# A change to a kernel

A Trainium2 kernel in Tile for eight cores. Each change is traced through the code before it is run; then its result is given, and at the end why.

## The inputs

From the reference program:

~~~python
D_MODEL = 1024
BATCH = 1
SEQ = 512
DEPTH = 1
N_HEADS = 8
HEAD_DIM = 64
ATT_WIDTH = N_HEADS * HEAD_DIM
LRU_WIDTH = 1024
LRU_BLOCKS = 8
LRU_BLOCK_DIM = LRU_WIDTH // LRU_BLOCKS
LRU_C = 8.0
CONV_WIDTH = 4
IN_PROJ = 3 * ATT_WIDTH + 2 * LRU_WIDTH
PL_DIM = 256
N_EXPERTS = 32
TOP_K = 4
D_EXPERT = 1024
SWIGLU_LIMIT = 7.0
SWIGLU_ALPHA = 1.702
Q_BLOCK = 128
MOE_BLOCK = 128
EPS = 1e-6
kernel_name = "hybrid_stickbreak_rglru_moe_block"
~~~

The reference program's inputs, by name, type and shape, before any split over the cores:

~~~text
x: bfloat16 [1, 512, 1024]
p: bfloat16 [1, 1, 512, 256]
norm_mix_g: bfloat16 [1, 1024]
w_in: bfloat16 [1, 1024, 3584]
conv_w: bfloat16 [1, 4, 1024]
conv_b: bfloat16 [1, 1024]
lru_wa: bfloat16 [1, 8, 128, 128]
lru_ba: bfloat16 [1, 1024]
lru_wx: bfloat16 [1, 8, 128, 128]
lru_bx: bfloat16 [1, 1024]
lru_lambda: bfloat16 [1, 1024]
w_att_out: bfloat16 [1, 512, 1024]
w_lru_out: bfloat16 [1, 1024, 1024]
w_merge: bfloat16 [1, 1024, 2048]
b_merge: bfloat16 [1, 2048]
w_out: bfloat16 [1, 1024, 1024]
norm_moe_g: bfloat16 [1, 1024]
w_router: bfloat16 [1, 1024, 32]
b_router: bfloat16 [1, 32]
w_gate_up: bfloat16 [1, 32, 1024, 2048]
b_gate_up: bfloat16 [1, 32, 2048]
w_down: bfloat16 [1, 32, 1024, 1024]
b_down: bfloat16 [1, 32, 1024]
norm_pl_g: bfloat16 [1, 1024]
w_pl_gate: bfloat16 [1, 1024, 1024]
b_pl_gate: bfloat16 [1, 1024]
w_pl_proj: bfloat16 [1, 256, 1024]
norm_pl_post_g: bfloat16 [1, 1024]
norm_final_g: bfloat16 [1024]
~~~

## The kernel

This version passes the check below.

~~~python
import contextlib
import concourse.bass as bass
import concourse.tile as tile
from concourse import mybir
ALL = ("core_a", "core_b", "hbm")
F16 = mybir.dt.float16
F32 = mybir.dt.float32
I32 = mybir.dt.int32
BF = mybir.dt.bfloat16
ACT = mybir.ActivationFunctionType
ALU = mybir.AluOpType
ENG = mybir.EngineType
P = 128
S = 512
D = 1024
CAP = 128
EPS = 1e-6
GROUPS = [list(range(8))]
NW = 11
def input_shard_spec():
    return {
        "conv_w": (None, None, ALL),
        "conv_b": (None, ALL),
        "lru_wa": (None, ALL, None, None),
        "lru_ba": (None, ALL),
        "lru_wx": (None, ALL, None, None),
        "lru_bx": (None, ALL),
        "lru_lambda": (None, ALL),
        "w_out": (None, ALL, None),
        "w_gate_up": (None, ALL, None, None),
        "b_gate_up": (None, ALL, None),
        "w_down": (None, ALL, None, None),
        "b_down": (None, ALL, None),
        "p": (None, None, ALL, None),
    }
def kernel(tc: tile.TileContext, ins: dict, outs: list) -> None:
    nc = tc.nc
    pid = nc.partition_id()
    ins = {k: h[tuple(slice(None) for _ in h.shape)] for k, h in ins.items()}
    outs = [h[tuple(slice(None) for _ in h.shape)] for h in outs]
    v, a, g, t = nc.vector, nc.scalar, nc.gpsimd, nc.tensor
    def all_gather(out_ap, in_ap, pattern, sizes=None):
        with tc.collective(replica_groups=GROUPS, shared_outs=[out_ap], sems=1) as cc:
            (recv,) = cc.sems
            inc = cc.remote_dma_broadcast_einops(out_ap, in_ap, remote_sem=recv, repeat=pattern, sizes=sizes)
            cc.wait_inc(recv, inc, acquire=[out_ap])
    def token_reduce_scatter(out, src, produce, parts):
        w = 4 // parts
        for i in range(parts):
            produce(range(w * i, w * i + w))
            o, x = out[16 * w * i:16 * w * (i + 1), :], src[:, w * i:w * i + w, :]
            with tc.collective(replica_groups=GROUPS, shared_outs=[o], shared_ins=[x], sems=1) as cc:
                inc = cc.remote_dma_broadcast_einops(o, x, remote_sem=cc.sems[0], reduce="R (S p) n f -> S (n p) f", op=ALU.add, sizes={"n": w})
                cc.wait_inc(cc.sems[0], inc, acquire=[o], acquire_for_writing=[x])
    with contextlib.ExitStack() as stack:
        const = stack.enter_context(tc.sbuf_pool(name="const", bufs=1))
        wexp = stack.enter_context(tc.sbuf_pool(name="wexp", bufs=1))
        ps = stack.enter_context(tc.psum_pool(name="ps", bufs=1))
        late = stack.enter_context(tc.sbuf_pool(name="late", bufs=1))
        pre_cm = tc.sbuf_pool(name="pre", bufs=1)
        pre = pre_cm.__enter__()
        def bank(dt=F32):
            return ps.tile([P, 2048 // mybir.dt.size(dt)], dt, tag="bank", bufs=8, name="bank")
        def warm(rhs, lhsT, n):
            o = bank()
            for _ in range(n):
                t.matmul(o[0:lhsT.shape[1], :], lhsT, rhs, start=True, stop=True)
        def after(*prior):
            st = contextlib.ExitStack()
            for p in prior:
                st.enter_context(tc.issue_after(p.ins))
            return st
        def act_tables(name, *prior):
            with after(*prior):
                return a.preload_act_table_set(name)
        chunks = [0]
        def chunk(shape=(P, 8, 512), dt=BF, name="w"):
            if name == "w":
                chunks[0] += 1
            if name.startswith("x") or NW < chunks[0] <= NW + 3:
                w = wexp.tile(list(shape), dt, tag="w3", bufs=3, name=name)
                return w
            return wexp.tile(list(shape), dt, tag="w", bufs=NW, name=name)
        xt = chunk((P, 4, D), BF, "xt")
        xr = ins["x"][0].rearrange("(n p) f -> p n f", p=P)
        for n in range(4):
            nc.sync.dma_start(out=xt[:, n, :], in_=xr[:, n, :])
        xs = chunk((P, 4, D), F16, "xs")
        xT = chunk((P, 8, S), F16, "xT")
        vr1 = pre.tile([18, P], BF, name="vr1")
        vr2 = pre.tile([112, P], BF, name="vr2")
        nc.sync.dma_start(out=vr1[0:8, :], in_=ins["norm_mix_g"][0].rearrange("(r c) -> r c", c=P))
        nc.scalar.dma_start(out=vr1[8:12, :], in_=ins["conv_w"][0])
        nc.scalar.dma_start(out=vr1[12:13, :], in_=ins["conv_b"])
        nc.scalar.dma_start(out=vr1[13:14, :], in_=ins["lru_ba"])
        bm = ins["b_merge"].rearrange("o (t r c) -> (o t) r c", t=2, c=P)
        nc.gpsimd.dma_start(out=vr1[14:15, :], in_=ins["lru_bx"])
        nc.gpsimd.dma_start(out=vr1[15:16, :], in_=ins["lru_lambda"])
        nc.gpsimd.dma_start(out=vr1[16:18, :], in_=bm[:, bass.ds(pid, 1), :].rearrange("t r c -> t (r c)"))
        ident = const.tile([P, P], F16, name="ident")
        identb = const.tile([P, P], BF, name="identb")
        ones = const.tile([P, P], F16, name="ones")
        negones = const.tile([P, P], F16, name="negones")
        negtri = const.tile([P, P], F16, name="negtri")
        trist = const.tile([P, P], F16, name="trist")
        iota1 = const.tile([P, CAP], F16, name="iota1")
        iota_f = const.tile([P, CAP], F32, name="iota_f")
        kc = const.tile([P, 4], F32, name="kc")
        g.memset(ones[:], 1.0)
        g.memset(kc[:, 0:1], -0.5)
        g.memset(kc[:, 1:2], 1e-18)
        g.affine_select(out=ident[:], in_=ones[:], compare_op=ALU.is_equal, fill=0.0, base=0, pattern=[[-1, P]], channel_multiplier=1)
        v.tensor_copy(identb[:], ident[:])
        mhalf = kc[:, 0:1]
        zt = const.tile([P, 512], F16, name="zt")
        v.memset(zt[:], 0.0)
        warm(zt[:], zt[:, 0:P], 15)
        win = ins["w_in"][0].rearrange("(k p) c -> p k c", p=P)
        wmg = ins["w_merge"][0].rearrange("(k p) c -> p k c", p=P)
        Wu = pre.tile([P, 8, P], BF, name="Wu")
        Wqk = pre.tile([P, 8, P], BF, name="Wqk")
        Wv = pre.tile([P, 8, 64], BF, name="Wv")
        Wg = pre.tile([P, 8, P], BF, name="Wg")
        Wma = pre.tile([P, 8, P], BF, name="Wma")
        Wml = pre.tile([P, 8, P], BF, name="Wml")
        Wa = pre.tile([P, P], BF, name="Wa")
        Wx = pre.tile([P, P], BF, name="Wx")
        Wao = pre.tile([P, 4, P], BF, name="Wao")
        Wlo = pre.tile([P, 8, P], BF, name="Wlo")
        Wo = pre.tile([P, D], BF, name="Wo")
        nc.sync.dma_start(out=Wu[:], in_=win[:, :, bass.ds(pid * 128 + 1536, 128)])
        nc.sync.dma_start(out=Wqk[:, :, 0:64], in_=win[:, :, bass.ds(pid * 64, 64)])
        nc.sync.dma_start(out=Wqk[:, :, 64:128], in_=win[:, :, bass.ds(pid * 64 + 512, 64)])
        nc.sync.dma_start(out=Wa[:], in_=ins["lru_wa"][0, 0])
        nc.sync.dma_start(out=Wx[:], in_=ins["lru_wx"][0, 0])
        nc.sync.dma_start(out=Wg[:], in_=win[:, :, bass.ds(pid * 128 + 2560, 128)])
        nc.sync.dma_start(out=Wv[:], in_=win[:, :, bass.ds(pid * 64 + 1024, 64)])
        nc.sync.dma_start(out=Wma[:], in_=wmg[:, :, bass.ds(pid * 128, 128)])
        nc.sync.dma_start(out=Wml[:], in_=wmg[:, :, bass.ds(pid * 128 + 1024, 128)])
        V = late.tile([P, 130], F32, name="V")
        vps = bank(BF)
        t.transpose(vps[:, 0:18], vr1[:], identb[0:18, 0:18])
        v.tensor_copy(V[:, 0:18], vps[:, 0:18])
        HB = late.tile([P, 4], F32, name="HB")
        v.tensor_scalar(HB[:, 0:2], V[:, 13:15], 0.5, None, ALU.mult)
        v.tensor_scalar(HB[:, 2:4], V[:, 16:18], 0.5, None, ALU.mult)
        ssq = pre.tile([P, 4], F32, name="ssq")
        rst = pre.tile([P, 4], F32, name="rst")
        tps = [bank(F16) for _ in range(4)]
        for n in range(4):
            if n % 2:
                a.activation(xs[:, n, :], xt[:, n, :], ACT.Square, accum_out=ssq[:, n:n + 1])
            else:
                v.scalar_tensor_tensor(xs[:, n, :], xt[:, n, :], 1.0, xt[:, n, :], ALU.mult, ALU.mult, accum_out=ssq[:, n:n + 1])
            v.tensor_scalar(rst[:, n:n + 1], ssq[:, n:n + 1], 1.0 / D, EPS, ALU.mult, ALU.add)
            lastpow = g.tensor_tensor(rst[:, n:n + 1], rst[:, n:n + 1], mhalf, ALU.pow)
            v.tensor_scalar(xs[:, n, :], xt[:, n, :], rst[:, n:n + 1], None, ALU.mult)
            for k in range(8):
                t.transpose(tps[k // 2][:, (k % 2) * 512 + n * P:(k % 2) * 512 + (n + 1) * P], xs[:, n, k * P:(k + 1) * P], ident[:])
        c2 = late.tile([P, 2], F32, name="c2")
        a.activation(c2[:, 1:2], V[:, 15:16], ACT.Softplus, scale=-1.0)
        v.tensor_scalar(c2[:, 0:1], c2[:, 1:2], 4.0, None, ALU.mult)
        v.tensor_scalar(c2[:, 1:2], c2[:, 1:2], -4.0, None, ALU.mult)
        for k in range(8):
            src = tps[k // 2][:, (k % 2) * 512:(k % 2) * 512 + 512]
            if k % 2:
                a.activation(xT[:, k, :], src, ACT.Copy, scale=V[:, k:k + 1])
            else:
                v.tensor_scalar(xT[:, k, :], src, V[:, k:k + 1], None, ALU.mult)
        wao = ins["w_att_out"][0].rearrange("(R m p) c -> R p m c", R=8, p=16)
        wlo = ins["w_lru_out"][0].rearrange("(R m p) c -> R p m c", R=8, p=16)
        xown = late.tile([64, D], BF, name="xown")
        wr = late.tile([P, 8, 32], BF, name="wr")
        brt = late.tile([64, 32], BF, name="brt")
        bpg = late.tile([1, D], BF, name="bpg")
        pt = late.tile([64, 256], BF, name="pt")
        gfin = late.tile([64, D], BF, name="gfin")
        plg = late.tile([64, D], F16, name="plg")
        fs = late.tile([64, 12], F32, name="fs")
        with tc.issue_after(lastpow.ins):
            for m in range(8):
                nc.gpsimd.dma_start(out=Wlo[:, m, :], in_=wlo[:, :, m, bass.ds(pid * 128, 128)])
            for m in range(4):
                nc.gpsimd.dma_start(out=Wao[:, m, :], in_=wao[:, :, m, bass.ds(pid * 128, 128)])
        g.memset(negones[:], -1.0)
        g.affine_select(out=negtri[:], in_=negones[:], compare_op=ALU.is_ge, fill=0.0, base=0, pattern=[[-1, P]], channel_multiplier=1)
        g.affine_select(out=trist[:], in_=ones[:], compare_op=ALU.is_gt, fill=0.0, base=0, pattern=[[1, P]], channel_multiplier=-1)
        g.iota(iota_f[:], pattern=[[1, CAP]], base=1, channel_multiplier=0, allow_small_or_imprecise_dtypes=True)
        g.tensor_copy(iota1[:], iota_f[:])
        nc.sync.dma_start(out=Wo[:], in_=ins["w_out"][0])
        gt = late.tile([P, 8, CAP], F16, name="gt")
        ut = late.tile([P, 8, CAP], F16, name="ut")
        yTs = [late.tile([P, 8, CAP], F16, name=f"yT{i}") for i in range(2)]
        for w in (gt, ut, *yTs):
            g.memset(w[:], 0.0)
        own = pre.tile([64, 3 * S], F16, name="own")
        gat = late.tile([P, 4, 3 * S], F16, name="gat", tag="gat")
        e2r = late.tile([64, D], F16, name="e2r")
        pay = late.tile([64, 1056], F16, name="pay")
        X = late.tile([P, 4, 3 * S], F16, name="X", tag="gat")
        Wgu = {}
        Wdn = {}
        held = {}
        def load_half(h):
            n, u = h // 2, h % 2
            e, part = n // 6, n % 6
            if u == 0:
                held[n] = chunk()
            w = held[n]
            k = slice(4 * u, 4 * u + 4)
            if 9 <= h < 32:
                dep = own[0:1, 2 * S - 1:3 * S:S] if h < 15 else (e2[0:1, 3, 511:1023:511] if h < 20 else pay[0:1, 1054:1056])
                g.tensor_copy(w[0:1, 0, u * 256:u * 256 + 2] if part < 4 else w[0:1, 4 * u, 0:2], dep)
            if part < 4:
                src = ins["w_gate_up"][0, e].rearrange("(k p) (u c) -> p k u c", p=P, u=2)[:, :, u, part * 256:(part + 1) * 256]
                nc.sync.dma_start(out=w[:, :, u * 256:(u + 1) * 256], in_=src)
                Wgu[e, part] = w
            else:
                hf = part - 4
                src = ins["w_down"][0, e].rearrange("(k p) c -> p k c", p=P)[:, k, hf * 512:(hf + 1) * 512]
                nc.sync.dma_start(out=w[:, k, :], in_=src)
                Wdn[e, hf] = w
        for h in range(6):
            load_half(h)
        nc.sync.dma_start(out=vr2[0:8, :], in_=ins["norm_moe_g"][0].rearrange("(r c) -> r c", c=P))
        nc.sync.dma_start(out=vr2[8:16, :], in_=ins["norm_pl_g"][0].rearrange("(r c) -> r c", c=P))
        nc.sync.dma_start(out=vr2[80:112, :], in_=ins["b_down"][0].rearrange("e (j c) -> (e j) c", c=P))
        nc.sync.dma_start(out=vr2[16:80, :], in_=ins["b_gate_up"][0].rearrange("e (j c) -> (e j) c", c=P))
        nc.sync.dma_start(out=xown[:], in_=ins["x"][0, bass.ds(pid * 64, 64), :])
        nc.sync.dma_start(out=wr[:], in_=ins["w_router"][0].rearrange("(k p) e -> p k e", p=P))
        nc.sync.dma_start(out=brt[:], in_=ins["b_router"].to_broadcast([64, 32]))
        nc.sync.dma_start(out=bpg[:], in_=ins["b_pl_gate"])
        nc.sync.dma_start(out=pt[:], in_=ins["p"][0, 0])
        nc.sync.dma_start(out=gfin[:], in_=ins["norm_final_g"].unsqueeze(0).to_broadcast([64, D]))
        for h in range(6, 9):
            load_half(h)
        def load_rest(lo, hi):
            for h in range(lo, hi):
                load_half(h)
        def proj(W):
            o = bank()
            for k in range(8):
                t.matmul(o[:], W[:, k, :], xT[:, k, :], start=(k == 0), stop=(k == 7))
            return o
        pu = proj(Wu)
        uc = pre.tile([P, S], F32, name="uc", tag="uca2")
        uch = pre.tile([P, S], F16, name="uch")
        v.tensor_scalar(uc[:], pu[:], V[:, 11:12], V[:, 12:13], ALU.mult, ALU.add)
        for j in range(2):
            sft = 3 - j
            v.scalar_tensor_tensor(uc[:, sft:S], pu[:, 0:S - sft], V[:, 8 + j:9 + j], uc[:, sft:S], ALU.mult, ALU.add)
        v.scalar_tensor_tensor(uch[:, 1:S], pu[:, 0:S - 1], V[:, 10:11], uc[:, 1:S], ALU.mult, ALU.add)
        v.tensor_copy(uch[:, 0:1], uc[:, 0:1])
        pqk = proj(Wqk)
        qT = pre.tile([64, S], F16, name="qT")
        kT = pre.tile([64, S], F16, name="kT")
        a.activation(qT[:], pqk[0:64, :], ACT.Copy, scale=0.125)
        a.copy(kT[:], pqk[64:128, :])
        sps = []
        for b in range(4):
            w = S - b * P
            pz = bank()
            t.matmul(pz[:, 0:w], kT[:, b * P:(b + 1) * P], qT[:, b * P:S], start=True, stop=True)
            sp = pre.tile([P, w], F16, name=f"sp{b}")
            last_sp = a.activation(sp[:], pz[:, 0:w], ACT.Softplus)
            v.tensor_tensor(sp[:, 0:P], sp[:, 0:P], trist[:], ALU.mult)
            sps.append(sp)
        prr = bank()
        t.matmul(prr[:], Wa[:], uch[:], start=True, stop=True)
        pii = bank()
        t.matmul(pii[:], Wx[:], uch[:], start=True, stop=True)
        pg = proj(Wg)
        tr = pre.tile([P, S], F32, name="tr")
        ti = pre.tile([P, S], F16, name="ti")
        tT = pre.tile([P, S], F32, name="tT")
        gl = pre.tile([P, S], F16, name="gl")
        at = pre.tile([P, S], F32, name="at")
        a2 = pre.tile([P, S], F32, name="a2", tag="uca2")
        hs = tr
        pre1 = act_tables("gelu_apprx_tanh_and_others", last_sp)
        with after(pre1):
            th = [a.activation(tr[:], prr[:], ACT.Tanh, bias=HB[:, 0:1], scale=0.5),
                  a.activation(tT[:], tr[:], ACT.Tanh, bias=c2[:, 0:1], scale=c2[:, 0:1]),
                  a.activation(ti[:], pii[:], ACT.Tanh, bias=HB[:, 1:2], scale=0.5),
                  a.activation(gl[:], pg[:], ACT.Gelu_apprx_tanh)]
        pre2 = act_tables("natural_log_exp_and_others", *th)
        with after(pre2):
            a.activation(at[:], tr[:], ACT.Exp, bias=c2[:, 1:2], scale=c2[:, 1:2])
        bt = pre.tile([P, S], F16, name="bt")
        rt_ = tT
        v.scalar_tensor_tensor(bt[:], ti[:], 1.0, uch[:], ALU.add, ALU.mult)
        v.tensor_tensor(a2[:], at[:], at[:], ALU.mult)
        v.scalar_tensor_tensor(a2[:], a2[:], 1.0, tT[:], ALU.add, ALU.mult)
        with after(pre2):
            a.activation(rt_[:], a2[:], ACT.Ln, bias=kc[:, 1:2])
            lexp = [a.activation(rt_[:], rt_[:], ACT.Exp, scale=-0.5)]
        v.tensor_tensor(a2[:], a2[:], rt_[:], ALU.mult)
        v.tensor_tensor(hs[:], a2[:], rt_[:], ALU.mult)
        v.tensor_tensor(a2[:], a2[:], bt[:], ALU.mult)
        v.scalar_tensor_tensor(a2[:], hs[:], 3.0, a2[:], ALU.subtract, ALU.mult)
        v.tensor_tensor_scan(hs[:], at[:], a2[:], 0.0, ALU.mult, ALU.add)
        for hf in range(2):
            v.tensor_tensor(own[:, hf * S:(hf + 1) * S], hs[hf * 64:(hf + 1) * 64, :], gl[hf * 64:(hf + 1) * 64, :], ALU.mult)
        pv = bank()
        for n in range(4):
            for k in range(8):
                t.matmul(pv[:, n * 64:(n + 1) * 64], xT[:, k, n * P:(n + 1) * P], Wv[:, k, :], start=(k == 0), stop=(k == 7))
        vv = pre.tile([P, 4, 64], F16, name="vv")
        v.tensor_copy(vv[:].rearrange("p a b -> p (a b)"), pv[:, 0:256])
        pat = bank()
        for b in range(4):
            w = S - b * P
            pw = bank()
            t.matmul(pw[:, 0:w], kT[:, b * P:(b + 1) * P], qT[:, b * P:S], start=True, stop=False)
            for c in range(b, 4):
                t.matmul(pw[:, (c - b) * P:w], (negtri if c == b else negones)[:], sps[c][:], start=False, stop=(c == 3))
            ww = pre.tile([P, S], F16, name="ww", tag="ww", bufs=2)
            with after(pre2):
                lexp.append(a.activation(ww[:, 0:w], pw[:, 0:w], ACT.Exp))
            v.tensor_tensor(ww[:, 0:P], ww[:, 0:P], trist[:], ALU.mult)
            t.matmul(pat[0:64, b * P:S], vv[:, b, :], ww[:, 0:w], start=(b == 0), stop=(b == 3))
        v.tensor_copy(own[:, 2 * S:3 * S], pat[0:64, :])
        pma = proj(Wma)
        pml = proj(Wml)
        ta = pre.tile([P, S], F16, name="ta")
        tl = pre.tile([P, S], F16, name="tl")
        pre3 = act_tables("exp_and_others", *lexp)
        with after(pre3):
            a.activation(ta[:], pma[:], ACT.Tanh, bias=HB[:, 2:3], scale=0.5)
            a.activation(tl[:], pml[:], ACT.Tanh, bias=HB[:, 3:4], scale=0.5)
        all_gather(gat[:], own[:], "R (n p) f -> S (R p) n f", sizes={"n": 4})
        load_rest(9, 15)
        warm(sps[0][:], trist[:], 16)
        v.tensor_scalar(tl[:], tl[:], -0.25, -0.25, ALU.mult, ALU.add)
        py = bank()
        for n in range(4):
            t.matmul(py[:], Wao[:, n, :], gat[:, n, 2 * S:3 * S], start=(n == 0), stop=(n == 3))
        m1 = uch
        m2 = bt
        mg = pre.tile([P, 4, 8, 16], F16, name="mg")
        v.scalar_tensor_tensor(m1[:], ta[:], 1.0, py[:], ALU.add, ALU.mult)
        py2 = bank()
        for hf in range(2):
            for n in range(4):
                t.matmul(py2[:], Wlo[:, hf * 4 + n, :], gat[:, n, hf * S:(hf + 1) * S], start=(hf + n == 0), stop=(hf + n == 4))
        v.tensor_tensor(m2[:], tl[:], py2[:], ALU.mult)
        v.tensor_tensor(mg[:], m1[:].rearrange("p (s n q) -> p n s q", s=8, n=4), m2[:].rearrange("p (s n q) -> p n s q", s=8, n=4), ALU.add)
        e2 = late.tile([P, 4, 3 * S], F16, name="e2", tag="gat")
        def out_proj(tiles):
            for n in tiles:
                for hf in range(2):
                    o = bank()
                    t.matmul(o[:], mg[:, n].rearrange("p s q -> p (s q)"), Wo[:, hf * 512:(hf + 1) * 512], start=True, stop=True)
                    if hf:
                        v.tensor_scalar(e2[:, n, hf * 512:(hf + 1) * 512], o[:], 0.5, None, ALU.mult)
                    else:
                        a.activation(e2[:, n, hf * 512:(hf + 1) * 512], o[:], ACT.Copy, scale=0.5)
        token_reduce_scatter(e2r, e2[:, :, 0:D], out_proj, 1)
        load_rest(15, 20)
        vps2 = bank(BF)
        t.transpose(vps2[:, 0:112], vr2[:], identb[0:112, 0:112])
        v.tensor_copy(V[:, 18:130], vps2[:, 0:112])
        wrg = late.tile([P, 8, 32], F16, name="wrg")
        v.tensor_tensor(wrg[:], wr[:], V[:, 18:26].unsqueeze(2).to_broadcast([P, 8, 32]), ALU.mult)
        h1 = late.tile([64, D], F32, name="h1")
        sc = late.tile([64, 8], F32, name="sc")
        jk = late.tile([64, D], F16, name="jk")
        for hf in range(2):
            c = slice(hf * 512, hf * 512 + 512)
            v.tensor_tensor(h1[:, c], xown[:, c], e2r[:, c], ALU.add)
            a.activation(jk[:, c], h1[:, c], ACT.Square, scale=1.0 / 32, accum_out=sc[:, hf:hf + 1])
        v.tensor_scalar(sc[:, 2:3], sc[:, 0:1], sc[:, 1:2], EPS, ALU.add, ALU.add)
        g.tensor_tensor(sc[:, 3:4], sc[:, 2:3], mhalf[0:64], ALU.pow)
        a.activation(pay[:, 0:512], h1[:, 0:512], ACT.Copy, scale=sc[:, 3:4])
        v.tensor_scalar(pay[:, 512:1024], h1[:, 512:1024], sc[:, 3:4], None, ALU.mult)
        x2T = late.tile([P, 8, 64], F16, name="x2T")
        tpx = bank(F16)
        for k in range(8):
            t.transpose(tpx[:, k * 64:(k + 1) * 64], pay[:, k * P:(k + 1) * P], ident[0:64, 0:64])
        v.tensor_copy(x2T[:].rearrange("p k q -> p (k q)"), tpx[:, 0:512])
        pl = bank()
        for k in range(8):
            t.matmul(pl[0:64, 0:32], x2T[:, k, :], wrg[:, k, :], start=(k == 0), stop=(k == 7))
        lg = late.tile([64, 32], F32, name="lg")
        m8 = late.tile([64, 8], F32, name="m8")
        ex = late.tile([64, 32], F32, name="ex")
        v.tensor_tensor(lg[:], pl[0:64, 0:32], brt[:], ALU.add)
        v.max(m8[:], lg[:])
        v.tensor_scalar(sc[:, 4:5], m8[:, 0:1], -1.0, None, ALU.mult)
        exps = a.activation(ex[:], lg[:], ACT.Exp, bias=sc[:, 4:5], scale=1.0)
        act_tables("sigmoid_and_others", exps)
        v.tensor_scalar(lg[:], lg[:], m8[:, 3:4], None, ALU.is_ge)
        v.scalar_tensor_tensor(ex[:], ex[:], 1.0, lg[:], ALU.mult, ALU.mult, accum_out=sc[:, 5:6])
        v.reciprocal(sc[:, 5:6], sc[:, 5:6])
        v.tensor_scalar(pay[:, 1024:1056], ex[:], sc[:, 5:6], None, ALU.mult)
        pre_cm.__exit__(None, None, None)
        mo = stack.enter_context(tc.sbuf_pool(name="moe", bufs=1))
        all_gather(X[:, :, 0:1056], pay[:], "R (n p) f -> S (R p) n f", sizes={"n": 4})
        load_rest(20, 48)
        warm(x2T[:].rearrange("p k q -> p (k q)"), trist[:], 13)
        Wpp = chunk()
        gpost = Wpp[0:64, 4:6, :].rearrange("p h c -> p (h c)")
        nc.sync.dma_start(out=Wpp[:, 0:4, :].rearrange("p (k h) c -> p k (h c)", h=2), in_=ins["w_pl_proj"][0].rearrange("(k p) c -> p k c", p=P))
        nc.sync.dma_start(out=gpost, in_=ins["norm_pl_post_g"].to_broadcast([64, D]))
        Wpg = []
        for hf in range(2):
            w = chunk()
            nc.sync.dma_start(out=w[:], in_=ins["w_pl_gate"][0].rearrange("(k p) c -> p k c", p=P)[:, :, hf * 512:(hf + 1) * 512])
            Wpg.append(w)
        G = mo.tile([P, 4, 4], F32, name="G")
        M = mo.tile([P, 4, 4], F16, name="M")
        v.tensor_copy(G[:], X[:, :, 1024:1056][:, :, bass.ds(pid * 4, 4)])
        v.tensor_scalar(M[:], G[:], 0.0, None, ALU.is_gt)
        pc = bank()
        for n in range(4):
            t.matmul(pc[:, 0:4], ones[:], M[:, n, :], start=(n == 0), stop=(n == 3))
        pp = bank()
        t.matmul(pp[:, 0:16], trist[:], M[:].rearrange("p n e -> p (n e)"), start=True, stop=False, skip_group_check=True)
        for n in range(3):
            for n2 in range(n + 1, 4):
                t.matmul(pp[:, n2 * 4:n2 * 4 + 4], ones[:], M[:, n, :], start=False, stop=(n == 2), skip_group_check=True)
        cnt = mo.tile([P, 4], I32, name="cnt")
        v.tensor_scalar(cnt[:], pc[:, 0:4], 16.0, float(CAP), ALU.max, ALU.min)
        pos1 = mo.tile([P, 4, 4], F32, name="pos1")
        v.scalar_tensor_tensor(pos1[:].rearrange("p n e -> p (n e)"), pp[:, 0:16], 1.0, M[:].rearrange("p n e -> p (n e)"), ALU.add, ALU.mult)
        Sel = mo.tile([P, 4, 4, CAP], BF, name="Sel")
        posh = mo.tile([P, 4, 4], F16, name="posh")
        v.tensor_copy(posh[:], pos1[:])
        SGT = mo.tile([P, 4, 4, P], F16, name="SGT")
        for e in range(4):
            v.tensor_tensor(Sel[:, :, e, :], iota1[:].unsqueeze(1).to_broadcast([P, 4, CAP]), posh[:, :, e:e + 1].to_broadcast([P, 4, CAP]), ALU.is_equal)
        rt, rv, ra = [], [], []
        def widths(e):
            val = nc.values_load(cnt[0:1, e:e + 1], engines=[ENG.PE, ENG.Activation, ENG.DVE], min_val=16, max_val=CAP,
                                 skip_runtime_bounds_check_because="clamped to [16, CAP] by the instruction that wrote it")
            for eng, lst in ((t, rt), (v, rv), (a, ra)):
                r = eng.shape_register(e)
                eng.move_shape([r], [[(1, val)]])
                lst.append(r)
        def gather(e):
            widths(e)
            xe = mo.tile([P, 8, CAP], BF, name="xe", tag="xe", bufs=4)
            for k4 in range(2):
                o = bank()
                for kk in range(4):
                    k = k4 * 4 + kk
                    for n in range(4):
                        t.matmul(o[:, kk * CAP:(kk + 1) * CAP].shape_from_register(rt[e]), X[:, n, k * P:(k + 1) * P],
                                 Sel[:, n, e, :].shape_from_register(rt[e]), start=(n == 0), stop=(n == 3))
                for kk in range(4):
                    k = k4 * 4 + kk
                    src = o[:, kk * CAP:(kk + 1) * CAP]
                    if kk % 2:
                        a.activation(xe[:, k, :].shape_from_register(ra[e]), src.shape_from_register(ra[e]), ACT.Copy, scale=V[:, 18 + k:19 + k])
                    else:
                        v.tensor_scalar(xe[:, k, :].shape_from_register(rv[e]), src.shape_from_register(rv[e]), V[:, 18 + k:19 + k], None, ALU.mult)
            return xe
        def scatter_weights(e):
            SG = mo.tile([P, 4, CAP], F16, name="SG", tag="SG", bufs=2)
            for n in range(4):
                v.tensor_scalar(SG[:, n, :], iota1[:], pos1[:, n, e:e + 1], G[:, n, e:e + 1], ALU.is_equal, ALU.mult)
            o = bank(F16)
            for n in range(4):
                t.transpose(o[:, n * P:(n + 1) * P], SG[:, n, :], ident[:])
            a.copy(SGT[:, e].rearrange("p n q -> p (n q)"), o[:, 0:512])
        def gate_up(e, xe):
            actT = mo.tile([P, 8, CAP], BF, name="actT", tag="actT", bufs=2)
            sg = mo.tile([P, 8, CAP], F16, name="sg", tag="sg", bufs=2)
            for j2 in range(4):
                W = Wgu[e, j2]
                o = bank()
                for q in range(4):
                    for k in range(8):
                        t.matmul(o[:, q * CAP:(q + 1) * CAP].shape_from_register(rt[e]), W[:, k, q * P:(q + 1) * P],
                                 xe[:, k, :].shape_from_register(rt[e]), start=(k == 0), stop=(k == 7))
                for q in range(2):
                    j = j2 * 2 + q
                    c = 34 + e * 16 + j
                    v.tensor_scalar(gt[:, j, :].shape_from_register(rv[e]), o[:, q * CAP:(q + 1) * CAP].shape_from_register(rv[e]),
                                    V[:, c:c + 1], 7.0, ALU.add, ALU.min)
                    a.activation(ut[:, j, :].shape_from_register(ra[e]), o[:, (q + 2) * CAP:(q + 3) * CAP].shape_from_register(ra[e]),
                                 ACT.Identity, bias=V[:, c + 8:c + 9])
                sl = slice(j2 * 2, j2 * 2 + 2)
                a.activation(sg[:, sl], gt[:, sl], ACT.Sigmoid, scale=1.702)
                v.tensor_scalar(ut[:, sl], ut[:, sl], 7.0, -7.0, ALU.min, ALU.max)
                v.tensor_tensor(sg[:, sl], sg[:, sl], gt[:, sl], ALU.mult)
                v.scalar_tensor_tensor(actT[:, sl], ut[:, sl], 1.0, sg[:, sl], ALU.add, ALU.mult)
            return actT
        ys = {}
        def down(e, actT):
            yT = yTs[e % 2]
            y = mo.tile([P, D], F16, name="y", tag="y", bufs=4)
            for hf in range(2):
                o = bank()
                for q in range(4):
                    for k in range(8):
                        t.matmul(o[:, q * CAP:(q + 1) * CAP].shape_from_register(rt[e]), Wdn[e, hf][:, k, q * P:(q + 1) * P],
                                 actT[:, k, :].shape_from_register(rt[e]), start=(k == 0), stop=(k == 7))
                for q in range(4):
                    d = hf * 4 + q
                    c = 98 + e * 8 + d
                    src = o[:, q * CAP:(q + 1) * CAP]
                    if q % 2:
                        a.activation(yT[:, d, :].shape_from_register(ra[e]), src.shape_from_register(ra[e]), ACT.Identity, bias=V[:, c:c + 1])
                    else:
                        v.tensor_scalar(yT[:, d, :].shape_from_register(rv[e]), src.shape_from_register(rv[e]), V[:, c:c + 1], None, ALU.add)
            o = bank(F16)
            for d in range(8):
                t.transpose(o[:, d * P:(d + 1) * P], yT[:, d, :], ident[:])
            for hf in range(2):
                (v.tensor_copy if hf else a.copy)(y[:, hf * 512:(hf + 1) * 512], o[:, hf * 512:(hf + 1) * 512])
            ys[e] = y
        e4r = e2r
        e4 = mo.tile([P, 4, D], F16, name="e4")
        xes = [gather(0), gather(1)]
        acts = [gate_up(0, xes[0])]
        scatter_weights(0)
        xes.append(gather(2))
        acts.append(gate_up(1, xes[1]))
        down(0, acts[0])
        scatter_weights(1)
        xes.append(gather(3))
        acts.append(gate_up(2, xes[2]))
        down(1, acts[1])
        scatter_weights(2)
        scatter_weights(3)
        down(2, acts[2])
        acts.append(gate_up(3, xes[3]))
        for n in range(4):
            for hf in range(2):
                o = bank()
                for i in range(3):
                    t.matmul(o[:], SGT[:, i, n, :], ys[i][:, hf * 512:(hf + 1) * 512], start=(i == 0), stop=(i == 2))
                (v.tensor_copy if hf else a.copy)(e4[:, n, hf * 512:(hf + 1) * 512], o[:])
        down(3, acts[3])
        def combine(tiles):
            for n in tiles:
                for hf in range(2):
                    o = bank()
                    dst = e4[:, n, hf * 512:(hf + 1) * 512]
                    if not hf:
                        t.matmul(o[:], ident[:], dst, start=True, stop=False)
                    t.matmul(o[:], SGT[:, 3, n, :], ys[3][:, hf * 512:(hf + 1) * 512], start=(hf == 1), stop=True)
                    if hf:
                        v.tensor_tensor(dst, o[:], dst, ALU.add)
                    else:
                        a.copy(dst, o[:])
        gs = mo.tile([64, D], F16, name="gs")
        token_reduce_scatter(e4r, e4[:, :, 0:D], combine, 2)
        ptT = mo.tile([P, 2, 64], BF, name="ptT")
        tb = bank(BF)
        for k in range(2):
            t.transpose(tb[:, k * 64:(k + 1) * 64], pt[:, k * P:(k + 1) * P], identb[0:64, 0:64])
        v.tensor_copy(ptT[:].rearrange("p k q -> p (k q)"), tb[:, 0:128])
        plv = X[0:64, 0, 0:D]
        for hf in range(2):
            o = bank()
            c = slice(hf * 512, hf * 512 + 512)
            for k in range(2):
                t.matmul(o[0:64, :], ptT[:, k, :], Wpp[:, 2 * k + hf, :], start=(k == 0), stop=(k == 1))
            v.tensor_copy(plv[:, c], o[0:64, :])
            a.activation(gs[:, c], o[0:64, :], ACT.Square, scale=1.0 / 32, accum_out=fs[:, hf:hf + 1])
        def rstd(i):
            v.tensor_scalar(fs[:, i + 2:i + 3], fs[:, i:i + 1], fs[:, i + 1:i + 2], EPS, ALU.add, ALU.add)
            g.tensor_tensor(fs[:, i + 3:i + 4], fs[:, i + 2:i + 3], mhalf[0:64], ALU.pow)
            return fs[:, i + 3:i + 4]
        r = rstd(0)
        v.scalar_tensor_tensor(plg[:], plv, r, gpost, ALU.mult, ALU.mult)
        warm(x2T[:].rearrange("p k q -> p (k q)"), trist[:], 40)
        hn = pay
        hg = mo.tile([64, D], F32, name="hg")
        jf = jk
        ob = pay[:, 0:1024].bitcast(BF)
        hnT = mo.tile([P, 8, 64], F16, name="hnT")
        for hf in range(2):
            c = slice(hf * 512, hf * 512 + 512)
            v.tensor_tensor(h1[:, c], h1[:, c], e4r[:, c], ALU.add)
            a.activation(jf[:, c], h1[:, c], ACT.Square, scale=1.0 / 32, accum_out=fs[:, 4 + hf:5 + hf])
        r = rstd(4)
        a.activation(hn[:, 0:512], h1[:, 0:512], ACT.Copy, scale=r)
        v.tensor_scalar(hn[:, 512:1024], h1[:, 512:1024], r, None, ALU.mult)
        tb2 = bank(F16)
        for k in range(8):
            t.transpose(tb2[:, k * 64:(k + 1) * 64], hn[:, k * P:(k + 1) * P], ident[0:64, 0:64])
        v.tensor_tensor(hnT[:], tb2[:, 0:512].rearrange("p (k q) -> p k q", k=8), V[:, 26:34].unsqueeze(2).to_broadcast([P, 8, 64]), ALU.mult)
        for hf in range(2):
            c = slice(hf * 512, hf * 512 + 512)
            o = bank()
            t.matmul(o[0:64, :], ones[0:1, 0:64], bpg[0:1, c], start=True, stop=False)
            for k in range(8):
                t.matmul(o[0:64, :], hnT[:, k, :], Wpg[hf][:, k, :], start=False, stop=(k == 7))
            a.activation(gs[:, c], o[0:64, :], ACT.Sigmoid)
            v.tensor_tensor(gs[:, c], gs[:, c], plg[:, c], ALU.mult)
            v.tensor_tensor(h1[:, c], h1[:, c], gs[:, c], ALU.add)
            a.activation(jf[:, c], h1[:, c], ACT.Square, scale=1.0 / 32, accum_out=fs[:, 8 + hf:9 + hf])
        for hf in range(2):
            c = slice(hf * 512, hf * 512 + 512)
            v.tensor_tensor(hg[:, c], h1[:, c], gfin[:, c], ALU.mult)
        r = rstd(8)
        a.activation(ob[:, 0:512], hg[:, 0:512], ACT.Copy, scale=r)
        v.tensor_scalar(ob[:, 512:1024], hg[:, 512:1024], r, None, ALU.mult)
        oall = chunk((P, 4, D), BF, "oall")
        all_gather(oall[:], ob, "R (n p) f -> S (R p) n f", sizes={"n": 4})
        osrc = outs[0][0].rearrange("(R n p) f -> R p n f", R=8, n=4)
        for n in range(4):
            (nc.scalar if n % 2 else nc.sync).dma_start(out=osrc[:, :, n, :], in_=oall[:, n, :])
~~~

## The check

Each version is built for the chip and then run in the instruction-level simulator with its race detector on. The run must end, and the outputs must be finite and agree with the reference within bounds. A version can fail by a data race, a semaphore race, a deadlock, NaN or inf, wrong values, a read of memory that it has not written, or a refusal by the build. The simulator fills memory that was never written with NaN and refuses most reads of bytes that still belong to an earlier tile. Tile gives a tile its slot at its first write; tiles of one tag take their slots in the order in which the code first writes them, while other ready work may be reordered; a deadlock over slots is found when the kernel is built.

## Change 1, to the kernel above

~~~diff
--- before.py
+++ after.py
@@ -421,6 +421,10 @@
                 t.matmul(pp[:, n2 * 4:n2 * 4 + 4], ones[:], M[:, n, :], start=False, stop=(n == 2), skip_group_check=True)
         cnt = mo.tile([P, 4], I32, name="cnt")
         v.tensor_scalar(cnt[:], pc[:, 0:4], 16.0, float(CAP), ALU.max, ALU.min)
+        cmax = mo.tile([P, 1], F32, name="cmax")
+        v.tensor_reduce(cmax[:], pc[:, 0:4], mybir.AxisListType.X, ALU.max)
+        cmi = mo.tile([P, 1], I32, name="cmi")
+        v.tensor_copy(cmi[:], cmax[:])
         pos1 = mo.tile([P, 4, 4], F32, name="pos1")
         v.scalar_tensor_tensor(pos1[:].rearrange("p n e -> p (n e)"), pp[:, 0:16], 1.0, M[:].rearrange("p n e -> p (n e)"), ALU.add, ALU.mult)
         Sel = mo.tile([P, 4, 4, CAP], BF, name="Sel")
@@ -533,6 +537,54 @@
                     t.matmul(o[:], SGT[:, i, n, :], ys[i][:, hf * 512:(hf + 1) * 512], start=(i == 0), stop=(i == 2))
                 (v.tensor_copy if hf else a.copy)(e4[:, n, hf * 512:(hf + 1) * 512], o[:])
         down(3, acts[3])
+        def overflow():
+            Gp = mo.tile([P, 4, 4], F32, name="Gp")
+            v.tensor_scalar(Gp[:], pos1[:], float(CAP), None, ALU.is_gt)
+            v.tensor_tensor(Gp[:], Gp[:], G[:], ALU.mult)
+            xf = chunk((P, 8, S), BF, "w_xf")
+            for k in range(8):
+                o = bank(F16)
+                for n in range(4):
+                    t.transpose(o[:, n * P:(n + 1) * P], X[:, n, k * P:(k + 1) * P], ident[:])
+                v.tensor_scalar(xf[:, k, :], o[:, 0:S], V[:, 18 + k:19 + k], None, ALU.mult)
+            af = chunk((P, 8, S), BF, "w_af")
+            sf = chunk((P, 8, S), F16, "w_sf")
+            brow = chunk((P, 8, 512), BF, "w_b")
+            wf = [chunk((P, 8, 512), BF, "w_f") for _ in range(2)]
+            for e in range(4):
+                for part in range(4):
+                    W = wf[part % 2]
+                    for u in range(2):
+                        src = ins["w_gate_up"][0, e].rearrange("(k p) (u c) -> p k u c", p=P, u=2)[:, :, u, part * 256:(part + 1) * 256]
+                        nc.sync.dma_start(out=W[:, :, u * 256:(u + 1) * 256], in_=src)
+                    for q in range(2):
+                        j = part * 2 + q
+                        c = 34 + e * 16 + j
+                        og, ou = bank(), bank()
+                        for k in range(8):
+                            t.matmul(og[:], W[:, k, q * P:(q + 1) * P], xf[:, k, :], start=(k == 0), stop=(k == 7))
+                        for k in range(8):
+                            t.matmul(ou[:], W[:, k, (q + 2) * P:(q + 3) * P], xf[:, k, :], start=(k == 0), stop=(k == 7))
+                        v.tensor_scalar(sf[:, 0, :], og[:], V[:, c:c + 1], 7.0, ALU.add, ALU.min)
+                        a.activation(sf[:, 2, :], sf[:, 0, :], ACT.Sigmoid, scale=1.702)
+                        v.tensor_scalar(sf[:, 1, :], ou[:], V[:, c + 8:c + 9], 7.0, ALU.add, ALU.min)
+                        v.tensor_scalar(sf[:, 1, :], sf[:, 1, :], -7.0, None, ALU.max)
+                        v.tensor_tensor(sf[:, 2, :], sf[:, 2, :], sf[:, 0, :], ALU.mult)
+                        v.scalar_tensor_tensor(af[:, j, :], sf[:, 1, :], 1.0, sf[:, 2, :], ALU.add, ALU.mult)
+                nc.sync.dma_start(out=brow[0:1, 0:2, :].rearrange("p h c -> p (h c)"), in_=ins["b_down"][0, e:e + 1, :])
+                for hf in range(2):
+                    W = wf[hf]
+                    nc.sync.dma_start(out=W[:], in_=ins["w_down"][0, e].rearrange("(k p) c -> p k c", p=P)[:, :, hf * 512:(hf + 1) * 512])
+                    for n in range(4):
+                        o = bank()
+                        t.matmul(o[:], ones[0:1, 0:P], brow[0:1, hf, :], start=True, stop=False)
+                        for k in range(8):
+                            t.matmul(o[:], af[:, k, n * P:(n + 1) * P], W[:, k, :], start=False, stop=(k == 7))
+                        dst = e4[:, n, hf * 512:(hf + 1) * 512]
+                        v.scalar_tensor_tensor(dst, o[:], Gp[:, n, e:e + 1], dst, ALU.mult, ALU.add)
+        over = nc.values_load(cmi[0:1, 0:1], min_val=0, max_val=S, skip_runtime_bounds_check_because="a count of at most S tokens")
+        with tc.If(over > CAP):
+            overflow()
         def combine(tiles):
             for n in tiles:
                 for hf in range(2):
~~~

### Trace

1. The diff, hunk by hunk.
   - Hunk 1 adds `cmax` (F32, [P,1]) and `cmi` (I32, [P,1]) to pool `mo`. It reads PSUM tile `pc`, columns 0:4.
   - Hunk 2a adds `overflow()`: `Gp` in `mo`, six `chunk` tiles, `bank` tiles, DMAs on `nc.sync`, and accumulation into `e4`.
   - Hunk 2b adds `over = nc.values_load(cmi[0:1, 0:1], ...)` and `with tc.If(over > CAP)`, between `down(3, acts[3])` and the second reduce-scatter.

2. Are the hunk 1 operands legal? `v.tensor_reduce(cmax[:], pc[:, 0:4], mybir.AxisListType.X, ALU.max)` has one PSUM input, reduces along the free dimension and writes SBUF in F32. `v.tensor_copy(cmi[:], cmax[:])` converts a whole number from 0 to 512, which is exact. Each `pc` column is an `ones` matmul over the mask, so row 0 holds the full count of each of the four experts. `pc` is complete at `stop=(n == 3)`, and the reduction follows as a tracked read. The F32 maximum involves no low-precision accumulation.

3. Is there space? The estimate lands close to 208 KiB, so it is added in bytes per partition, small tiles rounded up to 32.
   - `const`: seven F16/BF tiles of 256 = 1792, `iota_f` 512, `kc` 32, `zt` 1024, making 3360.
   - `wexp`: 11 × 8192 + 3 × 8192 = 114688.
   - `late`: V 544, HB 32, c2 32, xown 2048, wr 512, brt 64, bpg 2048, pt 512, gfin 2048, plg 2048, fs 64, gt and ut 4096, yT 4096, tag `gat` 12288, e2r 2048, pay 2112, wrg 512, h1 4096, sc 32, jk 2048, x2T 1024, lg/m8/ex 288, making 42592.
   - Old `mo`: G 64, M 32, cnt 32, pos1 64, posh 32, Sel 4096, SGT 4096, xe 8192, SG 2048, actT 4096, sg 4096, y 8192, e4 8192, gs 2048, ptT 256, hg 4096, hnT 1024, making 50656.
   - The old sum is 211296. The new tiles add 32 + 32 + 64 = 128, giving 211424. The Trainium skill's SBUF page leaves 224 − 16 = about 208 KiB, so about 1,400 bytes remain. The `pre` pool is gone by then, and it is smaller than `mo`.

4. Which tag do the six chunks take? None is named exactly `"w"`, so `chunks[0]` stays put. It counted 24 expert chunks (h to 47, n to 23) plus `Wpp` and two `Wpg`, giving 27. `"w_xf".startswith("x")` is false, and `11 < 27 <= 14` is false. All six therefore go to tag `w`, each 8 × 512 × 2 = 8192 bytes, so the slot does not grow.

5. Can those slots deadlock? Tag `w` in first-write order is: indices 0..10 for n = 0..10; 11..20 for n = 14..23; 21..23 for `Wpp`, `Wpg[0]`, `Wpg[1]`; 24..29 for the overflow tiles; 30 for `oall`.
   - By rotation, index 24 takes the slot of 13 (n = 16, `Wdn[2,0]`). Index 26 takes that of 15 (n = 18, `Wgu[3,0]`), index 29 that of 18 (n = 21), and `oall` that of 19 (n = 22).
   - The last readers are `down(2, ...)`, `gate_up(3, ...)` and `down(3, ...)`, all written before the `If`.
   - Only the three `Wpp`/`Wpg` tiles must stay alive across it: 3 + 6 = 9 of 11. No overflow tile waits on work placed after itself, so the cycle sought here does not exist.

6. Do the PSUM banks run out inside the block? `og, ou = bank(), bank()` holds two at a time, and the other loops hold one. Each is read in the same trip. No `bank` tile written earlier has a reader after the `If`: the `e4` prefix loop copies each `o` at once, and `down(3)` copies its transposes to `y`. Eight slots suffice.

7. Transpose and scale: `o = bank(F16)` is [P, 1024]. Four transposes of X blocks fill columns 0:512, and `v.tensor_scalar(xf[:, k, :], o[:, 0:S], V[:, 18 + k:19 + k], ...)` reads exactly those. X's columns k*P to 1023 were gathered. Does the later `plv = X[0:64, 0, 0:D]` clobber X first? Its write comes after these reads in the code, and Tile tracks that write-after-read through the `If`.

8. Expert loop, first trip e=0, part=0, q=0: c = 34. The two DMAs fill W columns 0:256 (u=0) and 256:512 (u=1). Gate reads 0:128, up reads 256:384. Biases are V[:,34] and V[:,42].
   - Middle trip e=1, part=2, q=1: j = 5, c = 55, W = `wf[0]` reloaded after part 0's matmuls, a tracked overwrite.
   - Last e=3, part=3, q=1: j = 7, c = 89, up bias 97; `b_down` starts at 98.
   - `sf` rows 0, 1, 2 are each written before use; `af` rows 0..7 are filled before the down matmuls.

9. Down part: `brow[0:1, 0:2, :]` receives 1024 values, and `brow[0:1, hf, :]` is the 512-wide moving operand. One K=1 bias matmul starts the bank, and eight matmuls accumulate. `v.scalar_tensor_tensor(dst, o[:], Gp[:, n, e:e + 1], dst, ...)` has a single PSUM tensor input, so the PSUM page's second-input hazard does not arise; Gp is an F32 pointer scalar and `dst` overlaps its input exactly. F16 `ones` against BF `brow` loads as two 2-byte operands.

10. Are the values right if the branch runs? `Gp` is G where pos1 > 128. `Sel` and SG match iota 1..128 only, so the two token sets are disjoint and nothing is added twice. `e4` already holds experts 0..2, and `combine` later adds expert 3 on top. If the branch does not run, `e4` is the old value, and no later line reads `Gp`, `xf` or the other branch tiles.

11. Is the control flow ordered? `values_load` with no `engines` has to cover every engine that enters the block, sync included; its default is not printed. `cmi` is written before it. The block is one scheduling unit with Tile's semaphores. Cores may diverge, but no collective is inside the block, so a core that takes the branch only arrives late at the reduce-scatter.

12. Neighbours on ScalarE: the branch uses only Sigmoid, inside the set chosen by `act_tables("sigmoid_and_others", exps)`. Shape registers are untouched, since all branch operands have static shapes.

13. Weighing: no certain fault was found. The riskiest new access is `oall` or another later user of a `w` slot whose overflow tile lives only inside the `If`; the tag sequence in step 5 and Tile's own release tracking close it. Residual doubt sits in the builder's treatment of the conditional and the margin of about 1,400 bytes. The forecast is a pass.

Verdict before the run: it passes the check (chance of passing: 71 in 100).

### Result

The version passed the check.

## Why change 1 passed

A near version deadlocked:

~~~text
concourse.bass_interp.DeadlockException: Deadlock detected!
Tile w_xf_2095 (needed by I-2091, BassTileConditionalBlock from kernel.py::585) is waiting for a slot of tag 'w' of pool 'wexp' (bufs=11); only 3 of that tag's slots are held (by w_723, w_726, w_728), but this control-flow block can't start until as many are free as its body uses.
If the tiles on a line above must be live at the same time, raise bufs= for their tag or give some of them another tag.
Core 0, ins I-3340, InstMatmult from kernel.py::593 deadlocked waiting for instruction I-3258, InstTensorScalarPtr from kernel.py::583 to complete in instruction I-3340
[cut]
~~~

From that version to this one:

~~~diff
--- before.py
+++ after.py
@@ -549,8 +549,10 @@
                 v.tensor_scalar(xf[:, k, :], o[:, 0:S], V[:, 18 + k:19 + k], None, ALU.mult)
             af = chunk((P, 8, S), BF, "w_af")
-            sf = chunk((P, 4, S), F16, "w_sf")
+            sf = chunk((P, 8, S), F16, "w_sf")
+            brow = chunk((P, 8, 512), BF, "w_b")
+            wf = [chunk((P, 8, 512), BF, "w_f") for _ in range(2)]
             for e in range(4):
                 for part in range(4):
-                    W = chunk((P, 8, 512), BF, "w_f")
+                    W = wf[part % 2]
                     for u in range(2):
                         src = ins["w_gate_up"][0, e].rearrange("(k p) (u c) -> p k u c", p=P, u=2)[:, :, u, part * 256:(part + 1) * 256]
@@ -570,12 +572,11 @@
                         v.tensor_tensor(sf[:, 2, :], sf[:, 2, :], sf[:, 0, :], ALU.mult)
                         v.scalar_tensor_tensor(af[:, j, :], sf[:, 1, :], 1.0, sf[:, 2, :], ALU.add, ALU.mult)
-                brow = chunk((1, D), BF, "w_b")
-                nc.sync.dma_start(out=brow[:], in_=ins["b_down"][0, e:e + 1, :])
+                nc.sync.dma_start(out=brow[0:1, 0:2, :].rearrange("p h c -> p (h c)"), in_=ins["b_down"][0, e:e + 1, :])
                 for hf in range(2):
-                    W = chunk((P, 8, 512), BF, "w_f")
+                    W = wf[hf]
                     nc.sync.dma_start(out=W[:], in_=ins["w_down"][0, e].rearrange("(k p) c -> p k c", p=P)[:, :, hf * 512:(hf + 1) * 512])
                     for n in range(4):
                         o = bank()
-                        t.matmul(o[:], ones[0:1, 0:P], brow[0:1, hf * 512:(hf + 1) * 512], start=True, stop=False)
+                        t.matmul(o[:], ones[0:1, 0:P], brow[0:1, hf, :], start=True, stop=False)
                         for k in range(8):
                             t.matmul(o[:], af[:, k, n * P:(n + 1) * P], W[:, k, :], start=False, stop=(k == 7))
~~~

The entry to the conditional block is where this could most easily have broken. The rule comes from the message: a control-flow block "can't start until as many are free as its body uses". Tag `w` has 11 slots.

At the `If`, three are held, likely `Wpp` and the two `Wpg`, whose readers stand after it. That leaves 8. This body writes six `w` tiles: `xf`, `af`, `sf`, `brow` and the two of `wf = [chunk((P, 8, 512), BF, "w_f") for _ in range(2)]`. Six fit in 8.

The near version called `chunk` inside its loops: `xf`, `af`, `sf`, then per expert four gate-up tiles, one `brow` and two down tiles, 3 + 4 × 7 = 31. The message does not print the demand. If it is capped at the tag's 11 slots, it still exceeds 8.

The two `Wpg` could not be released: their matmuls need `hnT`, which needs `e4r`, produced from `combine`, which needs the `e4` that the block writes. The message's waiting `InstMatmult` I-3340 is likely `combine`'s, and I-3258 likely the body's last write of `dst`. The build stopped there, so nothing reached a chip.

`W = wf[part % 2]` and `W = wf[hf]` reuse two tiles instead; each reload waits for the earlier matmuls as a tracked overwrite.

The trace in hindsight. Step 5 decided it: "3 + 6 = 9 of 11" recounts correctly, and six is below the 8 free. The step lacks the entry rule that the message states; its slot "rotation" is a guess, but the count does not need it.

The space sum is 211424 with about 1,400 bytes left, and columns 55, 89 and 97 are right. Step 6 closes the banks properly: the body writes 104 `bank` tiles, yet none is held across the block.

Step 13 names `oall` as the riskiest user, while the near version broke at `xf`'s entry to the block. Step 11 rested on the unprinted default of `values_load`; the pass settles that doubt and the margin for the build. Whether any core took the branch is not shown, so the pass does not show that the values it computes there are right.

To carry over. When a conditional block allocates tiles of a shared tag, compare the number its body uses with the slots left by tiles whose readers come after the block, because the block needs them free before it starts. Calls to allocate inside the body's unrolled loops count towards that number, though the demand cannot exceed the tag's own slots: this body writes 104 `bank` tiles, and it passed with 8 slots because none was held at its entry.
